# A change to a kernel

A Trainium2 kernel in raw Bass. Each change is traced through the code before it is run; then its result is given, and at the end why.

## The inputs

From the reference program:

~~~python
D_MODEL = 1024
BATCH = 1
SEQ = 512
DEPTH = 2
LRU_WIDTH = D_MODEL
LRU_BLOCKS = 8
LRU_BLOCK = LRU_WIDTH // LRU_BLOCKS
CONV_WIDTH = 4
LRU_C = 8.0
FOX_HEADS = 16
FOX_HEAD_DIM = D_MODEL // FOX_HEADS
FOX_WIDTH = FOX_HEADS * FOX_HEAD_DIM
FOX_BLOCK = 128
MLSTM_HEADS = 8
MLSTM_HEAD_DIM = D_MODEL // MLSTM_HEADS
MLSTM_WIDTH = MLSTM_HEADS * MLSTM_HEAD_DIM
MLSTM_CHUNK = 64
N_BRANCHES = 3
PEER_HEADS = 8
PEER_TOPK = 16
N_KEYS = 128
N_EXPERTS = N_KEYS * N_KEYS
PEER_QDIM = 256
PEER_HALF = PEER_QDIM // 2
PEER_BLOCK = 64
NORM_EPS = 1e-6
IN_SIZES = (LRU_WIDTH, 3 * FOX_WIDTH, FOX_HEADS, 3 * MLSTM_WIDTH, 2 * MLSTM_HEADS, MLSTM_WIDTH, N_BRANCHES * D_MODEL)
IN_COLS = LRU_WIDTH + 3 * FOX_WIDTH + FOX_HEADS + 3 * MLSTM_WIDTH + 2 * MLSTM_HEADS + MLSTM_WIDTH + N_BRANCHES * D_MODEL
kernel_name = 'hybrid_rglru_fox_mlstm_peer'
~~~

The reference program's inputs, by name, type and shape:

~~~text
x: float32 [1, 512, 1024]
norm1_w: float32 [2, 1024]
w_in: float32 [2, 1024, 11296]
lru_conv_w: float32 [2, 4, 1024]
lru_conv_b: float32 [2, 1024]
lru_wa: float32 [2, 8, 128, 128]
lru_ba: float32 [2, 1024]
lru_wx: float32 [2, 8, 128, 128]
lru_bx: float32 [2, 1024]
lru_lambda: float32 [2, 1024]
fox_fgate_b: float32 [2, 16]
mlstm_igate_b: float32 [2, 8]
mlstm_fgate_b: float32 [2, 8]
mlstm_norm_w: float32 [2, 1024]
merge_gate_b: float32 [2, 3072]
w_br_lru: float32 [2, 1024, 1024]
w_br_fox: float32 [2, 1024, 1024]
w_br_mlstm: float32 [2, 1024, 1024]
w_out: float32 [2, 1024, 1024]
norm2_w: float32 [2, 1024]
peer_wq: float32 [2, 1024, 2048]
peer_subkeys1: float32 [2, 128, 128]
peer_subkeys2: float32 [2, 128, 128]
peer_u: float32 [2, 16384, 1024]
peer_v: float32 [2, 16384, 1024]
final_norm_w: float32 [1024]
~~~

## The kernel

This version passes the check below. Parts that the changes do not touch are left out, as marked.

~~~python
from contextlib import ExitStack
from itertools import chain
import concourse.bass as bass
from concourse import mybir
import numpy as np
F32 = mybir.dt.float32
F32R = mybir.dt.float32r
I32 = mybir.dt.int32
U32 = mybir.dt.uint32
ALU = mybir.AluOpType
ACT = mybir.ActivationFunctionType
AX = mybir.AxisListType
# ... lines 13 to 40 left out
NCHUNK = N_KEYS
LEAD = 6
# ... lines 43 to 48 left out
TURN0, TURN_ROUNDS = LEAD + 1, 16
AHEAD = 4 * TURN_ROUNDS
# ... lines 51 to 53 left out
def turned_ahead(i):
    return TURN0 <= i < TURN0 + TURN_ROUNDS
def turned_here(i):
    return i if i < TURN0 else i - TURN_ROUNDS
ROUNDS = dict(LRU=2, FZ=1, FV=2, MA=4, FQ=3, MV=2, MB=4, MO=2, MQ=4, MC=4, OUT=2, WQ=4, UE=NCHUNK // 4, VE=NCHUNK // 4)
NROUND = sum(ROUNDS.values())
ROUND0 = {p: sum(list(ROUNDS.values())[:n]) for n, p in enumerate(ROUNDS)}
NSTREAM = 4 * ROUND0["UE"]
LOADS = {p: n for p, n in ROUNDS.items() if p not in ("WQ", "UE")}
# ... lines 63 to 65 left out
for _p, _n in ROUNDS.items():
# ... lines 67 to 85 left out
class Count:
    def __init__(self, sem, plan, credit=0):
        self.sem, self.plan, self.credit, self.start = sem, plan, credit, {}
        n = 0
        for phase, (iters, per) in plan.items():
            self.start[phase] = n
            n += iters * per
        self.total = n
    def at(self, L, phase, i, n):
        return L * self.total + i * self.plan[phase][1] + (self.start[phase] + n + self.credit)
# ... lines 96 to 129 left out
def build(nc, x_in, w_stream, w_lru, pvec, nrows, fnorm, u_tab, v_tab, out):
# ... lines 131 to 133 left out
    with ExitStack() as ctx:
        def sb(name, shape, dt=F32):
            return ctx.enter_context(nc.sbuf_tensor(name, shape, dt))
        def sem(name):
            return ctx.enter_context(nc.semaphore(name))
# ... lines 139 to 251 left out
        pick = att[:, 2432:2816].rearrange("p (a k) -> p a k", a=3)
        e1, e2, wts = (pick[:, n, :] for n in range(3))
        wts_s = att[:, 2816:2944]
        actv = att[:, 2944:3072]
        gact = att[:, 3072:3200]
        coef = att[:, 3200:3328]
        ssum = att[:, 3328:3336]
        posu = att[:, 3336:3464].bitcast(U32)
        vflat = vg[:, :, :].rearrange("p a n -> p (a n)")
        wst_at = [vflat[:, 4096:8192], att[:, 4096:8192]]
        wst = [a.rearrange("p (i t) -> p i t", t=WB) for a in wst_at]
        win_at = [wst_at[0][:, 0:2048], wst_at[0][:, 2048:4096], vflat[:, 0:1536], vflat[:, 1536:3072]]
        win = [a[:, 0:4 * (NB - 1) * WB].rearrange("p (b i t) -> p b i t", b=NB - 1, t=WB) for a in win_at]
        hot = [qk[:, 2 * b:2 * b + 2, :].rearrange("p z (t n) -> p z t n", n=N_KEYS) for b in range(2)]
        hot1, hot2 = ([hot[b][:, z, :, :] for b in range(2)] for z in range(2))
        pickT = bank[6][:, 0:3 * P].rearrange("p (a k) -> p a k", a=3)
        idx_p = bank[7][:, 0:256].rearrange("p (h a n) -> p h a n", a=2, n=TOPK)
        val_p = bank[7][:, 256:384].rearrange("p (h n) -> p h n", n=TOPK)
        pos_p = bank[7][:, 384:512].rearrange("p (a k) -> p a k", a=2)
        posu2 = bank[6][:, 384:512].bitcast(U32).rearrange("p (a k) -> p a k", a=2)
        gst = [gst_all[:, n * ND:(n + 1) * ND] for n in range(4)]
        gin = [qk[:, :, :].rearrange("p a n -> p (a n)")[:, 0:4 * ND].rearrange("p (s n) -> p s n", s=4),
               bflat[:, 0:4 * ND].rearrange("p (s n) -> p s n", s=4)]
        cf = [att[:, n * ND:(n + 1) * ND] for n in range(2)]
        ch = [nc.alloc_sbuf_tensor_at(f"ch{n}", [P, ND], F32R, offset=att_at + 4 * (1024 + n * ND)) for n in range(2)]
        cl = [nc.alloc_sbuf_tensor_at(f"cl{n}", [P, ND], F32R, offset=big_at + 4 * (4 * ND + n * ND)) for n in range(2)]
        def pcol(name, a, b=None):
            c0 = PV_COLS[name][0]
            return pv[:, c0 + a:c0 + (a + 1 if b is None else b)]
        def dcol(buf, at):
            return buf[:, ds(at, 1)]
        subk = pcol("sub", 0, 2 * P).rearrange("p (a n) -> p a n", a=2)
        x_loaded = [sem(f"x_loaded{t}") for t in range(TT)]
        fnw_loaded = sem("fnw_loaded")
        consts_ready = sem("consts_ready")
        pool_step = sem("pool_step")
        rows_clear = sem("rows_clear")
        params_ready = sem("params_ready")
        wgate_ready = sem("wgate_ready")
        nw_loaded = sem("nw_loaded")
        lruw_ready = sem("lruw_ready")
        w_ready = [sem(f"w_ready{s}") for s in range(4)]
        proj_done = sem("proj_done")
        g_ready = [sem(f"g_ready{q}") for q in range(NG)]
        g_stored = [sem(f"g_stored{s}") for s in range(4)]
        g_loaded = [sem(f"g_loaded{z}") for z in range(2)]
        w_stored = [sem(f"w_stored{z}") for z in range(2)]
        w_loaded = [sem(f"w_loaded{q}") for q in range(4)]
        wq_ready = [sem(f"wq_ready{s}") for s in range(4)]
        u_ready = [sem(f"u_ready{s}") for s in range(4)]
        ut_ready = [sem(f"ut_ready{s}") for s in range(4)]
        ahead_loaded = [sem(f"ahead_loaded{n}") for n in range(4)]
        ahead_done = sem("ahead_done")
        ahead_stored = [sem(f"ahead_stored{n}") for n in range(2)]
        out_done = sem("out_done")
        out_ready = sem("out_ready")
        waits_taken = sem("waits_taken")
        final_step = sem("final_step")
        drained_sem = [sem(f"drained{b}") for b in range(8)]
        drained = [Count(drained_sem[s], {p: (n, 1) for p, n in DRAINS.items()}, 1) for s in range(4)]
        work = [dict(N1=(1, 1), G=(1, int(b == 0)), LRU=(2, 2), COLS=(1, int(b == 3)),
                     FQ=(4, (8, 8, 16, 22)[b]), MQ=(4, (4, 4, 6, 6)[b]), N2=(1, 1), WQ=(4, 1),
                     UT=(DENSE, int(b == 2)), UW=(WROUNDS, 2 * int(b < 2)), ACC=(1, 1))
                for b in range(4)]
        drained += [Count(drained_sem[4 + b], {p: n for p, n in work[b].items() if p != "UT"}, 1) for b in range(4)]
        filled = {4 + b: Count(sem(f"filled{4 + b}"), {p: n for p, n in work[b].items() if p not in ("ACC", "N1", "N2")}) for b in range(4)}
        one = lambda *names: {n: (1, 1) for n in names}
        layer_done = Count(sem("layer_done"), one("L"), 1)
        each_tile = dict(N1=(1, TT), N2=(1, TT))
        square_done = Count(sem("square_done"), dict(N1=(1, 2 * TT), N2=(1, 2 * TT)))
        ms_ready = Count(sem("ms_ready"), each_tile)
        sd_ready = Count(sem("sd_ready"), each_tile)
        rstd_ready = Count(sem("rstd_ready"), each_tile)
        diag_ready = Count(sem("diag_ready"), each_tile)
        xt_filled = Count(sem("xt_filled"), dict(N1=(1, KC), N2=(1, KC)))
        out_tile = Count(sem("out_tile"), dict(OUT=(1, TT - 1)))
        value_tile = Count(sem("value_tile"), dict(VE=(1, DENSE - 1)))
        nwc_loaded = sem("nwc_loaded")
        xh_ready = Count(sem("xh_ready"), dict(N1=(1, KC), N2=(1, KC)))
        split = dict(G=(1, 1), **{p: (n, 4) for p, n in ROUNDS.items() if p != "VE"})
# ... lines 332 to 338 stand in the diff
        y_lo_ready = Count(sem("y_lo_ready"), dict(LRU=(1, 2), FQ=(4, 1), MQ=(4, 1), MC=(4, 1)))
        hn_ready = Count(sem("hn_ready"), one("N2"))
        zexp_in = Count(sem("zexp_in"), one("P", "G"))
        zexp_out = Count(sem("zexp_out"), one("P", "G"))
        rows_ready = Count(sem("rows_ready"), dict(G=(1, 3)))
        tap_ready = Count(sem("tap_ready"), dict(LRU=(2, 4)))
        th_free = Count(sem("th_free"), dict(LRU=(1, 1)))
        xc_free = Count(sem("xc_free"), dict(LRU=(1, 1)))
        la_ready = Count(sem("la_ready"), dict(LRU=(2, 1)))
        ea_ready = Count(sem("ea_ready"), dict(LRU=(2, 2)))
        q_ready = Count(sem("q_ready"), dict(LRU=(2, 1)))
        sq_ready = Count(sem("sq_ready"), dict(LRU=(2, 1)))
        lru_done = Count(sem("lru_done"), dict(LRU=(2, 1)), 1)
        merged_ready = Count(sem("merged_ready"), dict(MB=(4, 2), MC=(4, 2)), 1)
        sel_ready = Count(sem("sel_ready"), dict(FQ=(4, 1), MQ=(4, 2)))
        srow_ready = Count(sem("srow_ready"), dict(FQ=(4, 16)))
        prob_ready = Count(sem("prob_ready"), dict(FQ=(4, 16)), 2)
        rinv_ready = Count(sem("rinv_ready"), dict(FQ=(4, 16)))
        gdm_ready = Count(sem("gdm_ready"), dict(MQ=(4, 2)))
        dec_ready = Count(sem("dec_ready"), dict(MQ=(4, 8)))
        wts_ready = Count(sem("wts_ready"), dict(MQ=(4, 8)))
        h_ready = Count(sem("h_ready"), dict(MQ=(4, 2)))
        y7_hi_ready = Count(sem("y7_hi_ready"), one("MQ"))
        y7_lo_ready = Count(sem("y7_lo_ready"), one("MQ"))
        hc_ready = Count(sem("hc_ready"), dict(MQ=(4, 2)))
        hsq_ready = Count(sem("hsq_ready"), dict(MQ=(4, 2)))
        dsq_ready = Count(sem("dsq_ready"), dict(MQ=(4, 2)))
        dev_ready = Count(sem("dev_ready"), dict(MQ=(4, 2)))
        ml_y = Count(sem("ml_y"), dict(MQ=(4, 2)), 2)
        og_done = Count(sem("og_done"), dict(MO=(2, 4)))
        best_done = Count(sem("best_done"), dict(WQ=(4, 1)), 1)
        wsm_in = Count(sem("wsm_in"), dict(T=(TT, 1)))
        wsm_out = Count(sem("wsm_out"), dict(T=(TT, 1)))
        chosen = Count(sem("chosen"), dict(T=(DENSE, 1)))
        eidx_ready = Count(sem("eidx_ready"), dict(T=(1, 2)))
        ones_ready = Count(sem("ones_ready"), dict(UW=(WROUNDS, 4)))
        hot_ready = Count(sem("hot_ready"), dict(UW=(WROUNDS, 4)))
        g_used = Count(sem("g_used"), dict(U=(1, SLOTS), V=(1, SLOTS)))
        gact_ready = Count(sem("gact_ready"), one("V"))
        cf_ready = Count(sem("cf_ready"), vsplit)
        ch_ready = Count(sem("ch_ready"), vsplit)
        cl_ready = Count(sem("cl_ready"), vsplit)
        dve_step = Count(sem("dve_step"), dict(
            P=(1, 17), GE=(1, 1), LRU=(1, 32), G=(1, 22), FQ=(4, 16), MQ=(4, 6),
            WQ=(3, 82)))
        last_key_step = Count(sem("last_key_step"), dict(REST=(1, 80)))
        choose_step = Count(sem("choose_step"), dict(T=(DENSE, 69)))
        sparse_step = Count(sem("sparse_step"), dict(S=(1, 73)))
        dve_total = dve_step.total
        def stand(eng):
            eng.sem_inc(waits_taken, 1)
        def rnd(L, phase, i):
            return L * NROUND + i + ROUND0[phase]
        def loaded(L, phase, i):
            return 16 * (L * NLOAD + i + LOAD0[phase]) + 16
        def sums(count, L, name):
            return count[FILL[name]].at(L, "MQ", 0, FILLS[FILL[name]].index(name) + 1)
        def sums_of(count, L, what, p, i):
            first = int(what in "GM")
            name = f"{what}{first}{p}"
            return count[FILL[name]].at(L, "MQ", 0, 6 * i + (FILLS[FILL[name]].index(name) + 1 - 6 * first))
        TILES = dict(N1=(SP_T, 0, 1, 2), N2=(0, 1, 2, 3))
        TURN_BANK = dict(N1=[2, 3, 4, 5, 6, 7, 0, 1], N2=[4, 5, 6, 7, 0, 1, 2, 3])
        TURN_LATE = dict(N1=2, N2=0)
        def drnd(L, phase, i):
            return L * NDRAIN + i + DRAIN0[phase]
        def slots_done(L, phase, i, n):
            return 4 * rnd(L, phase, i) + (n + 4)
        def turned_half(t, i):
            return hn[:, t, :].rearrange("p (c q b) -> p q c b", q=4, b=32)[:, 2 * i:2 * i + 2, :, :]
        def half_by_block(half):
            return half.rearrange("p (q c b) -> p q c b", q=2, b=32)
        block = ctx.enter_context(nc.Block())
        @block.sync
        def _(sp):
            for t in TILES["N1"]:
                sp.dma_start(x[:, t, :], x_in[t * P:(t + 1) * P, :]).then_inc(x_loaded[t], 16)
            def load_params(L):
                sp.dma_start(nwc[:, 0, :], nrows[2 * L].rearrange("(c p) -> p c", p=P),
                             allow_slow_non_contiguous=True).then_inc(nwc_loaded, 16)
# ... lines 419 to 444 left out
            def ahead_store(L, n, z, turned=None):
                sp.wait_ge(ahead_done, AHEAD * L + (n + 1))
                stand(sp)
                sp.dma_start(u_turned[ds(n, 1), :, :].rearrange("o p n -> (o p) n"), ahead_turned[z] if turned is None else turned)\
# ... lines 449 to 496 left out
            def expert_round(L, i, store=True, gone=0, behind=False):
                for s in range(4):
                    if behind:
                        sp.wait_ge(split_ready.sem, split_ready.at(L, "UE", i, s - 3))
                    else:
                        sp.wait_ge(turned.sem, turned.at(L, "UE", i - gone, s - 3))
# ... lines 503 to 505 left out
            def turned_round(L, i):
                for s in range(4):
                    sp.wait_ge(split_ready.sem, split_ready.at(L, "UE", i, s - 3))
# ... lines 509 to 514 left out
            def store_gelu(L, i, s):
                sp.wait_ge(drained_sem[s], drnd(L, "UE", i) + 2)
# ... lines 517 to 525 left out
            with sp.Fori(0, DEPTH) as L:
# ... lines 527 to 546 left out
                with sp.Fori(0, ROUNDS["WQ"]) as i:
                    query_round(L, i)
                for s in range(2):
                    sp.wait_ge(split_ready.sem, split_ready.at(L, "UE", 0, s - 3))
                    load_expert(L, 0, s)
                load_expert(L, 0, 2)
                sp.wait_ge(proj_done, slots_done(L, "UE", 0, 0))
# ... lines 554 to 565 left out
                with sp.Fori(0, TURN_ROUNDS // 4) as b:
# ... lines 567 to 570 left out
                b = TURN_ROUNDS // 4
                for z in range(2):
                    expert_round(L, 4 * b + TURN0 + 2 * z, gone=TURN_ROUNDS, behind=z == 0)
                    expert_round(L, 4 * b + TURN0 + 1 + 2 * z, gone=TURN_ROUNDS)
                    block_out(b, z)
                b = NB // 2 - 1
                expert_round(L, 4 * b + LEAD + 1, gone=TURN_ROUNDS)
                expert_round(L, 4 * b + LEAD + 2, gone=TURN_ROUNDS)
                block_out(b, 0)
                for i in range(4 * b + LEAD + 3, SPILLED + 1):
                    expert_round(L, i, gone=TURN_ROUNDS)
# ... lines 582 to 584 left out
                for i in range(SPILLED + 1, ROUNDS["UE"]):
                    expert_round(L, i, store=False, gone=TURN_ROUNDS)
# ... lines 587 to 589 left out
                for s in range(2, 4):
                    sp.wait_ge(turned.sem, turned.at(L, "UE", turned_here(ROUNDS["UE"] - 1), s - 1))
                    load_value(L, SPILLED, s, 0)
                load_weights(SPILLED + 1, 1)
                for s in range(2):
                    sp.wait_ge(split_ready.sem, split_ready.at(L, "UE", ROUNDS["UE"] - 1, s + 3))
                    load_value(L, SPILLED + 1, s)
                sp.wait_ge(proj_done, slots_done(L, "UE", ROUNDS["UE"] - 1, 4))
# ... lines 598 to 614 left out
                with sp.Fori(0, (ROUNDS["VE"] - 4) // 4) as k:
                    for y in range(4):
                        value_round(4 * k + (2 + y), y)
                for y in range(2):
                    value_round(ROUNDS["VE"] - 2 + y, y, False)
# ... lines 620 to 628 left out
        def _(pool):
# ... lines 630 to 660 left out
            def expert_low(L, r, s):
                pool.wait_ge(hi_done.sem, hi_done.at(L, "UE", r, s + 1))
# ... lines 663 to 676 left out
            def split_round(L, ph, i, slots=range(4)):
                for s in slots:
                    if ph == "WQ":
                        pool.wait_ge(wq_ready[s], 64 * (ROUNDS["WQ"] * L + i) + 64)
# ... lines 681 to 684 left out
            def split_rounds(L, ph):
                with pool.Fori(0, ROUNDS[ph]) as i:
                    split_round(L, ph, i)
            with pool.Fori(0, DEPTH) as L:
# ... lines 689 to 740 left out
                for c in range(4 * TURN0, 2 * NCHUNK):
                    if c < NCHUNK:
                        expert_low(L, c // 4, c % 4)
                    elif c % 2 == 0:
                        value_low(L, c // 4 - ROUNDS["UE"], c % 4)
# ... lines 746 to 757 left out
        def _(pe):
            for b in range(8):
                pe.sem_inc(drained_sem[b], 1)
# ... lines 761 to 874 left out
            with pe.Fori(0, DEPTH) as L:
# ... lines 876 to 1090 left out
                def experts(i, s):
                    pe.wait_ge(hi_done.sem, hi_done.at(L, "UE", i, s + 1))
                    pe.wait_ge(drained_sem[(s + 2) % 4], drnd(L, "UE", i) + 1 + s // 2)
# ... lines 1094 to 1098 left out
                    pe.wait_ge(split_ready.sem, split_ready.at(L, "UE", i, s + 1))
# ... lines 1100 to 1103 left out
                for s in range(2):
                    pe.wait_ge(drained_sem[s], drnd(L, "UE", 0) + 1)
# ... lines 1106 to 1109 left out
                for d in range(DENSE):
                    pe.wait_ge(chosen.sem, chosen.at(L, "T", d, 1))
                    if d == 0:
                        pe.wait_ge(drained_sem[6], drained[6].at(L, "WQ", ROUNDS["WQ"] - 1, 1))
# ... lines 1114 to 1129 left out
                for i in range(LEAD + WROUNDS, ROUNDS["UE"]):
# ... lines 1131 to 1172 left out
                last = ROUNDS["VE"] - 1
# ... lines 1174 to 1183 left out
        def _(act):
            act.sem_inc(prob_ready.sem, 2)
            act.wait_ge(pool_step, 10)
            for stored in g_stored + w_stored + ahead_stored:
                act.sem_inc(stored, 16)
# ... lines 1189 to 1247 left out
            with act.Fori(0, DEPTH) as L:
# ... lines 1249 to 1398 left out
                def numerator(i, p):
# ... lines 1400 to 1403 left out
                    act.sem_inc(h_ready.sem, 1)
# ... lines 1405 to 1480 left out
                def expert_high(i, s):
                    if isinstance(i, int) and turned_ahead(i):
                        act.wait_ge(ut_ready[s], 16 * TURN_ROUNDS * L + 16 * (i - TURN0 + 1))
                        src = raw[s]
                    else:
                        act.wait_ge(turned.sem, turned.at(L, "UE", turned_here(i) if isinstance(i, int) else i, s + 1))
                        src = ring[2 + s % 2]
                    act.wait_ge(proj_done, slots_done(L, "UE", i, s - 1))
# ... lines 1489 to 1493 left out
                def gelu_of(i, s):
                    act.wait_ge(proj_done, slots_done(L, "UE", i, s + 1))
# ... lines 1496 to 1544 left out
                for i in range(LEAD + WROUNDS, ROUNDS["UE"] - 1):
                    round_of(i)
                round_of(ROUNDS["UE"] - 1, last=True)
# ... lines 1548 to 1560 left out
                with act.Fori(1, ROUNDS["VE"]) as i:
# ... lines 1562 to 1564 left out
        def _(dve):
            V = nc.vector
            dve.sem_inc(proj_done, 4)
            for c in (layer_done, lru_done, ml_y, merged_ready, best_done):
                dve.sem_inc(c.sem, c.credit)
# ... lines 1570 to 1668 left out
            with dve.Fori(0, DEPTH) as L:
# ... lines 1670 to 1871 left out
                def weigh(i, p):
                    for s in range(TT):
# ... lines 1874 to 1880 left out
                        dve.sem_inc(wts_ready.sem, 1)
# ... lines 1882 to 1888 left out
                def centre(i, p):
# ... lines 1890 to 1893 left out
                    dve.sem_inc(hc_ready.sem, 1)
# ... lines 1895 to 2005 left out
                LAST = ROUNDS["WQ"] - 1
# ... lines 2007 to 2021 left out
                with dve.Fori(0, LAST) as i:
# ... lines 2023 to 2026 left out
                    dve.sem_inc(best_done.sem, 1)
# ... lines 2028 to 2032 left out
                def choose(t, w):
# ... lines 2034 to 2037 left out
                    new = PEER_H - PEER_H // ROUNDS["WQ"]
# ... lines 2039 to 2103 left out
                        dve.wait_ge(gact_ready.sem, gact_ready.at(L, "V", 0, 1))
                        c.step(V.tensor_tensor(coef, gact, wts_s, ALU.mult))
                        c.wait()
                    else:
                        ins.then_inc(chosen.sem, 1)
                    c.close()
                    yield
                KEYS_PIECES = 5
                PIECES = 2 * 14 + 2
                BEFORE_SOFT = PIECES - 1
                def advance(pieces, count):
                    for _ in range(count):
                        next(pieces)
                def turn(n):
                    if turned_ahead(n // 4):
                        return
                    dve.wait_ge(u_ready[n % 4], 64 * ((ROUNDS["UE"] - TURN_ROUNDS) * L + turned_here(n // 4) + 1))
                    dve.wait_ge(split_ready.sem, split_ready.at(L, "UE", 0, n - 1))
                    turn_block(ring[2 + n % 2], raw[n % 4]).then_inc(turned.sem, 1)
                turn(0)
                keys_wait(LAST)
                for s in range(2, 4):
                    dve.wait_ge(drained_sem[s], drnd(L, "UE", 0) + 1)
                V.scalar_tensor_tensor(out=pair[:, :], in0=x[:, SP_T, :], scalar=stat[:, 3, SP_T:SP_T + 1], in1=nwb[:, :],
                                       op0=ALU.mult, op1=ALU.mult).then_inc(hn_ready.sem, 1)
                turn(1)
                dve.wait_ge(hn_ready.sem, hn_ready.at(L, "N2", 0, 1))
                stand(dve)
                upto = KEYS_PIECES + BEFORE_SOFT
                first = chain(best_keys(last_keys, LAST, 0, 1), choose(0, wts))
                sparse_choice = choose(SP_T, wts_s)
                second = chain(best_keys(last_keys, LAST, SP_T, SP_T + 1), sparse_choice)
                early = 12
                pieces = [shares(upto, 4 * LEAD - 8) + [0, 1], [0] * (4 * LEAD - 6) + shares(early, 4)]
                for n in range(2, 4 * LEAD):
                    for choice, steps in zip((first, second), pieces):
                        advance(choice, sum(steps[n - 2:n - 1]))
                    turn(n)
                def one_hots(k, s):
                    b, at = s % 2, 16 * (k % 8) + 4 * s
                    dve.wait_ge(filled[4 + b].sem, filled[4 + b].at(L, "UW", k, s // 2))
                    if k % 8 == 0 and s == 0:
                        dve.wait_ge(filled[6].sem, filled[6].at(L, "UT", k // 8, 1))
                    if k % 8 == 0 and s == 0:
                        V.tensor_copy(pickw, pickT[:, 2, :])
                    for z in range(2):
                        ins = V.tensor_tensor(hot[b][:, z, :, :], pickT[:, z, at:at + 4].unsqueeze(2).to_broadcast([P, 4, N_KEYS]),
                                              iota_k[:, :].unsqueeze(1).to_broadcast([P, 4, N_KEYS]), ALU.is_equal)
                    ins.then_inc(ones_ready.sem, 1)
                def landed(n):
                    return 16 * (L * -(-(2 * SLOTS - n % NG) // NG) + n // NG + 1)
                def dot(n):
                    dve.wait_ge(g_ready[n % NG], landed(n))
                    if n == 0:
                        dve.wait_ge(hn_ready.sem, hn_ready.at(L, "N2", 0, 1))
                    V.scalar_tensor_tensor(out=grow[n % NG], in0=grow[n % NG], scalar=1.0, in1=pair[:, :],
                                           op0=ALU.mult, op1=ALU.mult, accum_out=actv[:, n:n + 1])\
                        .then_inc(g_used.sem, 1)
                def add_row(n):
                    dve.wait_ge(g_ready[(SLOTS + n) % NG], landed(SLOTS + n))
                    dve.wait_ge(g_used.sem, g_used.at(L, "V", 0, n))
                    V.scalar_tensor_tensor(out=pair[:, :] if n < SLOTS - 1 else x[:, SP_T, :], in0=grow[(SLOTS + n) % NG],
                                           scalar=coef[:, n:n + 1], in1=pair[:, :] if n else x[:, SP_T, :],
                                           op0=ALU.mult, op1=ALU.add)\
                        .then_inc(g_used.sem, 1)
                used = 0
                pieces = [shares(upto - early, 10), [0] * 10 + shares(upto, 20) + [0, 1], [0] * 32 + shares(upto, 30) + [0, 1]]
                choices = [second,
                           chain(best_keys(last_keys, LAST, 1, 2), choose(1, wts)),
                           chain(best_keys(last_keys, LAST, 2, 3), choose(2, wts))]
                for n in range(4 * LEAD, NCHUNK):
                    turn(n)
                    j = n - 4 * LEAD
                    if j < 4 * WROUNDS:
                        one_hots(j // 4, j % 4)
                    for choice, steps in zip(choices, pieces):
                        advance(choice, sum(steps[j:j + 1]))
                    for _ in range(ROWS[n]):
                        dot(used)
                        used += 1
# ... lines 2184 to 2189 stand in the diff
                        dve.wait_ge(drained_sem[s], drnd(L, "UE", SPILLED + i) + 2)
                    else:
                        dve.wait_ge(g_loaded[i % 2], 16 * (L * (SPILLED // 2) + i // 2))
                    dve.wait_ge(w_loaded[q], 16 * (L * (ROUNDS["VE"] // 4) + i // 4 + 1))
                    if i or s > 1:
                        dve.wait_ge(ch_ready.sem, ch_ready.at(L, "VE", i, s - 1))
                    by_block = [a.rearrange("p (b t) -> p b t", t=WB) for a in (cf[s % 2], gin[i % 2][:, s, :])]
                    kept = wst[1][:, (4 * (i + SPILLED) + s) % NCHUNK, :]
                    V.tensor_tensor(by_block[0][:, NB - 1, :], by_block[1][:, NB - 1, :], kept, ALU.mult)
                    V.tensor_tensor(by_block[0][:, 0:NB - 1, :], by_block[1][:, 0:NB - 1, :],
                                    win[q][:, :, s, :], ALU.mult).then_inc(cf_ready.sem, 1)
                def coefs_low(i, s):
                    dve.wait_ge(ch_ready.sem, ch_ready.at(L, "VE", i, s + 1))
                    dve.wait_ge(proj_done, slots_done(L, "VE", i, s - 1))
                    V.tensor_tensor(cl[s % 2][:, :], cf[s % 2], ch[s % 2][:, :].bitcast(F32), ALU.subtract)\
                        .then_inc(cl_ready.sem, 1)
                def value_low(i, s):
                    dve.wait_ge(vhi_done.sem, vhi_done.at(L, "VE", i, s + 1))
                    V.tensor_tensor(w_lo[s % 2][:, :], value_rows[min(i, 1)][s], w_hi[s % 2][:, :].bitcast(F32), ALU.subtract)\
                        .then_inc(vlo_ready[s % 2].sem, 1)
                used = 0
                coefs(0, 0)
                coefs_low(0, 0)
                for n in range(NCHUNK):
                    if n + 1 < NCHUNK:
                        coefs((n + 1) // 4, (n + 1) % 4)
                    if n == 4:
                        for _ in sparse_choice:
                            pass
                    for _ in range(ROWS[NCHUNK + n]):
                        add_row(used)
                        used += 1
                    if n + 1 < NCHUNK:
                        if n % 2 == 0:
                            value_low((n + 1) // 4, (n + 1) % 4)
                        coefs_low((n + 1) // 4, (n + 1) % 4)
                V.tensor_scalar(first_expert[:, :], first_expert[:, :], float(N_KEYS * N_KEYS), None, ALU.add)\
                    .then_inc(layer_done.sem, 1)
                dve.wait_ge(g_used.sem, g_used.at(L, "V", 0, SLOTS))
                for b in (2, 3):
                    dve.sem_inc(drained_sem[b], 1)
                def residual(k):
                    t = k - 1
                    if t < DENSE - 1:
                        dve.wait_ge(value_tile.sem, value_tile.at(L, "VE", 0, t + 1))
                    else:
                        dve.wait_ge(proj_done, slots_done(L, "VE", ROUNDS["VE"] - 1, 4))
                    for h in range(2):
                        b = (4, 5, 6, 7, 0, 1)[2 * t + h]
                        xs = x[:, t, SEQ * h:SEQ * h + SEQ]
                        V.tensor_tensor(xs, bank[b][:, :], xs, ALU.add).then_inc(drained_sem[b], 1)
                stand(dve)
                with dve.Fori(0, 1):
                    token_factors(L + 1, residual)
            dve.wait_ge(diag_ready.sem, diag_ready.at(DEPTH, "N1", 0, TT))
            dve.wait_ge(fnw_loaded, 16)
            for t in range(TT):
                scale_rows(t, nwb[:, :]).then_inc(out_ready, 1)
def _rows_of(w, c0, n=P):
    return w[:, c0:c0 + n].reshape(KC, P, n).transpose(1, 0, 2).reshape(P, KC * n)
def _token_chunks(w, c0):
    return [w[2 * P * s:2 * P * (s + 1), c0:c0 + SEQ].reshape(2, P, SEQ).transpose(1, 0, 2).reshape(P, 2 * SEQ)
            for s in range(4)]
def _stream(w_in, w_lru, w_fox, w_ml, w_out, wq):
    chunks = []
    for i in range(2):
        chunks += [_rows_of(w_in, C_LRU + (4 * i + s) * P) for s in range(4)]
    for i in range(2):
        chunks += _token_chunks(w_in, C_FOX + 2 * D + i * SEQ)
    def merge(w, b):
        for j in range(0, KC, 2):
            chunks.extend(_rows_of(w_in, C_GATE + b * D + (j + n) * P) for n in range(2))
            chunks.extend(_rows_of(w, (j + n) * P) for n in range(2))
    def pairs(c0):
        for j in range(KC):
            chunks.append(_rows_of(w_in, c0 + j * P))
            chunks.append(_rows_of(w_in, c0 + D + j * P))
    merge(w_lru, 0)
    pairs(C_FOX)
    for i in range(2):
        chunks += _token_chunks(w_in, C_ML + 2 * D + i * SEQ)
    merge(w_fox, 1)
    for j in range(KC):
        chunks.append(_rows_of(w_in, C_O + j * P))
    pairs(C_ML)
    merge(w_ml, 2)
    for i in range(2):
        chunks += _token_chunks(w_out, i * SEQ)
    for j in range(2 * KC):
        chunks.append(_rows_of(wq, j * P))
    return chunks
def kernel(x, norm1_w, w_in, lru_conv_w, lru_conv_b, lru_wa, lru_ba, lru_wx, lru_bx, lru_lambda,
           fox_fgate_b, mlstm_igate_b, mlstm_fgate_b, mlstm_norm_w, merge_gate_b,
           w_br_lru, w_br_fox, w_br_mlstm, w_out, norm2_w,
           peer_wq, peer_subkeys1, peer_subkeys2, peer_u, peer_v, final_norm_w):
    import concourse.bacc as bacc
    from concourse.bass_utils import run_bass_kernel_spmd as run
    def column(v):
        return np.asarray(v).reshape(-1, P).T
    def column_of(v, n):
        c = np.zeros((P, 1), np.float32)
        c[0:n, 0] = v
        return c
    stream, pvs, lru = [], [], []
    for L in range(DEPTH):
        w = np.asarray(w_in[L])
        stream += _stream(w, np.asarray(w_br_lru[L]), np.asarray(w_br_fox[L]), np.asarray(w_br_mlstm[L]),
                          np.asarray(w_out[L]), np.asarray(peer_wq[L]))
        wgate = np.concatenate([w[:, C_MLF:C_MLF + ML_H], w[:, C_FOXF:C_FOXF + FOX_H],
                                np.zeros((D, I_ROW - NROW), np.float32), w[:, C_MLI:C_MLI + ML_H]], axis=1)
        fb = np.concatenate([np.asarray(mlstm_fgate_b[L]), np.asarray(fox_fgate_b[L])])
        pvs.append(np.concatenate([
            column(lru_conv_w[L]), column(lru_conv_b[L]), column(lru_ba[L]), column(lru_bx[L]),
            column(merge_gate_b[L]), column(lru_lambda[L]), column(mlstm_norm_w[L]),
            column_of(fb, NROW), column_of(np.asarray(mlstm_igate_b[L]), ML_H),
            np.asarray(peer_subkeys1[L]).T, np.asarray(peer_subkeys2[L]).T, _rows_of(wgate, 0, GATES)], axis=1))
        both = np.stack([np.asarray(lru_wa[L]), np.asarray(lru_wx[L])], axis=1)
        lru.append(both.reshape(2, 4, 2, P, P).transpose(0, 3, 1, 2, 4).reshape(2, P, D))
    arrays = {
# ... lines 2309 to 2323 left out
~~~

## The check

Each version is built for the chip and then run in the instruction-level simulator with its race detector on. The run must end, and the outputs must be finite and agree with the reference within bounds. A version can fail by a data race, a semaphore race, a deadlock, NaN or inf, wrong values, a read of memory that it has not written, or a refusal by the build. The simulator fills memory that was never written with NaN and refuses most reads of bytes that still belong to an earlier tile.

## Change 1, to the kernel above

~~~diff
--- before.py
+++ after.py
@@ -332,7 +332,7 @@
         vsplit = dict(VE=(ROUNDS["VE"], 4))
         hi_done = Count(sem("hi_done"), split)
         split_ready = Count(sem("split_ready"), split)
-        turned = Count(sem("turned"), dict(UE=(ROUNDS["UE"] - TURN_ROUNDS, 4)))
+        turned = Count(sem("turned"), dict(UE=(ROUNDS["UE"] - TURN_ROUNDS, 4), END=(1, 1)))
         vhi_done = Count(sem("vhi_done"), vsplit)
         vlo_ready = [Count(sem(f"vlo_ready{b}"), dict(VE=(ROUNDS["VE"], 2))) for b in range(2)]
         y_hi_ready = Count(sem("y_hi_ready"), dict(LRU=(2, 1), FQ=(4, 2), MQ=(4, 1), MC=(4, 1)))
@@ -2184,6 +2184,7 @@
                     if j == 63:
                         dve.sem_inc(best_done.sem, 1)
                         last_keys.close()
+                dve.sem_inc(turned.sem, 1)
                 def coefs(i, s):
                     q = i % 4
                     if i < KEPT:
~~~

### Trace

1. Inventory.
   - Hunk 1: the plan of `turned` gains `END=(1, 1)`, so its per-layer total grows by one. No buffer, bank or shape changes.
   - Hunk 2: one `dve.sem_inc(turned.sem, 1)` is added on the Vector queue, after the `for n in range(4 * LEAD, NCHUNK)` loop and before `coefs(0, 0)`, once per layer.

2. Arithmetic of the plan. `N_KEYS` = 128, so `ROUNDS["UE"]` = 32. With `TURN_ROUNDS` = 16 the UE part is 16 × 4 = 64, and the total goes from 64 to 65. `Count.at` gives L·65 + 4·i + n, because UE comes first in the dict and starts at 0. Layer 0 uses targets 1 to 64 and END makes 65. Layer 1 uses 66 to 129 and END makes 130.

3. Do the increments match that total? `turn(n)` returns at once for `turned_ahead(n // 4)`, meaning rounds 7 to 22, n = 28 to 91. It increments for n = 0 to 27 (28 times) and n = 92 to 127 (36 times), 64 in all. The added increment makes 65. Layer 1's first turn therefore brings the semaphore to 66, which equals `turned.at(1, "UE", 0, 1)`. The totals close, so no deadlock comes from the count.

4. Do the printed users follow the new base? `expert_round` waits on `turned.at(L, "UE", i - gone, s - 3)`, `expert_high` on `turned.at(L, "UE", turned_here(i), s + 1)`, and the sync queue on `turned_here(ROUNDS["UE"] - 1)`. All take their base from `self.total`. Any use in left-out lines cannot be checked.

5. Which waits lie next to the new value? `turned_here(31)` = 15. For s = 3 `expert_high(31, 3)` waits for 60 + 4 = 64 in layer 0 and 129 in layer 1. It then takes `src = ring[2 + s % 2]`, which is `ring[3]`. `turn(127)` writes `ring[2 + 127 % 2]` = `ring[3]`. So 64 must mean that `turn_block` of n = 127 has finished. The sync wait for s = 3 is `at(L, "UE", 15, 2)` = 62, and for s = 2 it is 61.

6. Question: can the added increment supply the 64th count before `turn(127)` completes? The turn signals by `turn_block(...).then_inc(turned.sem, 1)`, on completion of the engine instruction. The new one is a bare `dve.sem_inc`, a semaphore operation with no data. The Trainium skill's PSUM page states that sequencer-only instructions, semaphore ops among them, wait only for earlier instructions to be dispatched, not completed, and that such an increment is not a completion signal.

7. Does anything between the two close it? After `turn(127)`, j = 103. The `one_hots` call depends on `WROUNDS`, whose value is left out. `advance` uses `steps[103:104]`; the pieces' lists are near 32 + 30 + 2 long, so they are exhausted. `dot(used)` may follow; it waits on `g_ready[n % NG]`, a gather semaphore, and increments `g_used`. Its wait proves nothing about the completion of `turn(127)`. If `one_hots` ran, its waits would be on `filled`, signals of matmul work. No printed wait on `turned` itself stands before the added line. Queued dots would merely sit behind the turn in the engine FIFO while the sequencer runs on, though a wait in front of one could delay it in practice.

8. Concrete schedule, layer 0. Turns 0 to 126 that count have landed: the value is 63. `turn(127)` is dispatched and still writing `ring[3]`. `dve.sem_inc` fires: the value is 64. The Scalar queue's wait for 64 passes, and `expert_high(31, 3)` can read `ring[3]` half written. The wait for 64 can be met either by the turn's completion or by the bare increment.

9. Does another wait of `expert_high` restore the order? It also waits on `proj_done` at `slots_done(L, "UE", 31, 2)`, which is a matmul slot two before. That product uses earlier slots and does not depend on `turn(127)`. The order stays open.

10. Contrast with neighbours. `dve.sem_inc(drained_sem[b], 1)` near the end of the layer follows `dve.wait_ge(g_used.sem, ...)`, which names all SLOTS additions finished. The added line has no such wait. The bare `best_done` increment at j = 63 signals a semaphore whose other printed increments are also bare, so it does not mix completion and sequencer increments there.

11. Other effects of the added line: it waits for nothing, so it cannot block. At the layer boundary, layer 1's first turn needs `u_ready` and `split_ready`; its target of 66 needs all 65 earlier counts, and a missing one would only delay the waiter.

12. Weighing. Counts and bases agree, so a hang is unlikely. The fault is the unordered pair of increments around value 64 (129 in layer 1), which a detector of semaphore races would report. The data race on `ring[3]` is its consequence and wrong values would need an unlucky schedule. The remaining doubt is whether the detector treats a queue's bare increment as ordered behind its engine work. The forecast is a semaphore race.

Verdict before the run: it fails with a semaphore race (chance of passing: 25 in 100).

### Result

The version failed with a semaphore race.

~~~text
SemaphoreRace: DVE (I-23959) increments semaphore 183:turned from 64 to 65 and is not ordered after Activation (I-18973)'s wait for it >= 63, which can be met by DVE (I-23945) (incremented it to 63) and also by this update: on hardware the wait may pass after either.
~~~

## Trying a fix

Steps 6 to 8 found this fault. The update from 64 to 65 is the bare increment of `turned`. The message pairs it with `expert_high(31, 2)`'s wait for 63, met by `turn(126)`. A repair must order it behind all 64 turns.

~~~diff
--- before.py
+++ after.py
@@ -2185,4 +2185,5 @@
                         dve.sem_inc(best_done.sem, 1)
                         last_keys.close()
+                dve.wait_ge(turned.sem, turned.at(L, "UE", turned_here(ROUNDS["UE"] - 1), 4))
                 dve.sem_inc(turned.sem, 1)
                 def coefs(i, s):
~~~

The new wait asks for 65·L + 64, so the bare increment follows every turn that a Scalar or sync wait of the layer counts, including those to 63 and 64. Each turn is already issued on the Vector queue and needs nothing from behind the wait, so no deadlock should arise. The total stays 65 and no space is used. What remains is a second fault in left-out lines that this one hid, which seems unlikely. Chance of passing: 93 in 100.

The patched version passed the check.

The run confirms that the patch cures the race: the bare increment now follows the counts that the layer's printed waits on `turned` need (not run on a chip). "A repair must order it behind all 64 turns" is too strong, since ordering it after those waits have passed also suffices. `END` is kept. The patch gives up the Vector queue's freedom to go on to `coefs(0, 0)` before `turn(127)` completes.

## Why change 1 failed

An increment that a wait did not count is safe once it is ordered after that wait or after the increments that the wait counted; the added line had neither order. Before the change `turned` rose in the printed lines only on completion of `turn_block`, so each count stood for a finished block. By the skill's rule on sequencer operations, a chip could read a half-written block (not run).

The trace in hindsight. Steps 6 to 8 decided it. Step 12 is too narrow: "The fault is the unordered pair of increments around value 64 (129 in layer 1)". The run reported the wait one count lower, and the code leaves the same hole at 64. Step 12's doubt whether a queue's bare increment counts as ordered is settled: with no wait or explicit drain in front of it that covers the engine work, it does not. Step 7 rested partly on the left-out `WROUNDS` and on the left-out `shares`. Step 11's last clause, "a missing one would only delay the waiter", holds only for a late count: with one missing for good, a wait that needs it would stay unmet, which is a deadlock. The data race on `ring[3]` is not named by the message; in the patched version the bare increment cannot supply the count that opens it.

To carry over. When a bare `sem_inc` is added to a semaphore that engine completions also raise, check each wait on it that the new count could help to meet, not only the last: where the wait does not count it, the bare increment must be ordered either after that wait or after the increments that the wait counts, for example by a wait on the incrementing queue, as here.
